# A change to a kernel

A Trainium2 kernel in Tile. Each change is traced through the code before it is run; then its result is given, and at the end why.

## The inputs

From the reference program:

~~~python
D_MODEL = 1024
BATCH = 1
SEQ = 512
DEPTH = 2
N_Q_HEADS = 8
N_KV_HEADS = 2
HEAD_DIM = 64
ATTN_WIDTH = N_Q_HEADS * HEAD_DIM
KV_WIDTH = N_KV_HEADS * HEAD_DIM
WINDOW = 128
ATTN_BLOCK = 128
GMLP_GROUPS = 4
GMLP_GROUP_DIM = 128
GMLP_WIDTH = GMLP_GROUPS * GMLP_GROUP_DIM
CHUNK = 128
SPLITS = (ATTN_WIDTH, KV_WIDTH, KV_WIDTH, ATTN_WIDTH,
          GMLP_WIDTH, GMLP_WIDTH, GMLP_WIDTH, D_MODEL, D_MODEL)
IN_WIDTH = sum(SPLITS)
ALPHA = (2 * DEPTH) ** 0.25
BETA = (8 * DEPTH) ** -0.25
LN_EPS = 1e-5
NSA_HEADS = 8
NSA_GROUPS = 2
NSA_HPG = NSA_HEADS // NSA_GROUPS
CMP_LEN = 32
CMP_STRIDE = 16
CMP_HIDDEN = 256
SEL_BLK = 64
N_SEL = 16
WINDOW_2 = 512
DSA_HEADS = 8
DSA_KV_RANK = 128
IDX_HEADS = 8
IDX_DIM = 64
DSA_TOPK = 256
DIFF_HEADS = 8
DIFF_DIM = 64
D_FF = 4 * D_MODEL
NUM_BUCKETS = 32
MAX_DISTANCE = 128
REL_HEADS = NSA_HEADS + DSA_HEADS
QBLK = 128
N_EVEN = (DEPTH + 1) // 2
N_ODD = DEPTH // 2
ALPHA_2 = (2 * DEPTH) ** 0.25
BETA_2 = (8 * DEPTH) ** -0.25
def setup_inputs(seed=0):
    out = dict(first_inputs(seed))
    for name, value in second_inputs(seed + 1).items():
        if name != "x":
            out[name + "_2"] = value
    return out
def setup_inputs(seed=0):
    import zlib
    import numpy as np
    out = dict(_drawn_inputs(seed))
    spreads = {}
    factors = {'b_in': 8.0,
     'attn_sinks': 8.0,
     'gmlp_ln_g': 8.0,
     'gmlp_ln_b': 8.0,
     'w_spatial': 2.811,
     'b_spatial': 8.0,
     'ada_b_2': 3.633,
     'nsa_pe_k_2': 8.0,
     'nsa_w1_k_2': 3.494,
     'nsa_w2_k_2': 3.588,
     'dsa_kv_norm_2': 8.0,
     'diff_subln_2': 8.0}
    for name, (base, spread) in spreads.items():
        noise = np.random.default_rng([zlib.crc32(name.encode()), seed]).standard_normal(out[name].shape)
        drawn = base * np.exp(spread * noise) if base else spread * noise
        out[name] = __import__('jax').numpy.asarray(drawn.astype(out[name].dtype))
    for name, factor in factors.items():
        out[name] = (out[name] * factor).astype(out[name].dtype)
    return out
~~~

## The kernel

This version passes the check below. Parts that the changes do not touch are left out, as marked.

~~~python
import math
from contextlib import ExitStack
from types import SimpleNamespace
import numpy as np
import concourse.bass as bass
from concourse import mybir
from concourse.masks import make_identity
F32 = mybir.dt.float32
F32R = mybir.dt.float32r
BF16 = mybir.dt.bfloat16
AF = mybir.ActivationFunctionType
ALU = mybir.AluOpType
AX = mybir.AxisListType
PSUM = bass.MemoryType.PSUM
DRAM = bass.MemoryType.DRAM
P = 128
S = 512
NT = S // P
D = 1024
KD = D // P
ALPHA = 4.0 ** 0.25
EPS = 1e-5
NEG = 1e30
def _c(a):
    return np.ascontiguousarray(a)
def fpack(w):
    k, c = w.shape
    return _c(w.reshape(k // P, P, c // P, P).transpose(2, 1, 0, 3).reshape(c // P, P, k))
def bpack(wa, wg):
    def one(w):
        return w.reshape(4, P, -1, P).transpose(2, 1, 0, 3).reshape(-1, P, 512)
    return _c(np.concatenate([one(wa), one(wg)], 2))
def tpack(w, n=512):
    k, c = w.shape
    return _c(w.reshape(k // 256, 2, P, c // n, n).transpose(3, 0, 2, 1, 4).reshape(-1, P, 2 * n))
def cols(v):
    v = v.reshape(-1, P)
    return _c(v.T)
# ... lines 39 to 103 left out
def bucket_table():
    n = np.arange(640) - 127
    nf = np.maximum(n, 1).astype(np.float32)
    large = 16 + (np.log(nf / np.float32(16)) / np.float32(math.log(8)) * np.float32(16)).astype(np.int32)
    b = np.where(n < 16, n, np.minimum(large, 31))
    t = np.zeros((33, 640), np.float32)
    t[:32] = (np.arange(32)[:, None] == b) & (n >= 0)
    t[32] = np.where(n < 0, NEG, 0.0)
    return t
class Ctx:
    def __init__(g, ctx, tc, A):
        nc = tc.nc
        g.tc, g.nc, g.A = tc, nc, A
        pool = lambda name, bufs, **k: ctx.enter_context(tc.tile_pool(name=name, bufs=bufs, **k))
# ... lines 118 to 127 left out
    def psum(g):
        return g.psp.tile([P, 512], F32, tag="ps", name="ps")
    def t2(g, shape=(P, 512), dtype=F32, name="t2"):
        return g.t2p.tile(list(shape), dtype, tag="t2", name=name)
    def k8(g, shape, dtype=F32, name="k8"):
        return g.k8p.tile(list(shape), dtype, tag="k8", name=name)
    def small(g, shape, name, bufs=2):
        return g.sm.tile([P] + list(shape), F32, tag=name, name=name, bufs=bufs)
    def _load(g, j):
        if j < len(g.plan) and j not in g.raws:
            ap, whole = g.plan[j]
            n = ap.shape[-1]
            r = g.rawp.tile([P, 1024], F32, tag="raw", name="raw")
            g.nc.sync.dma_start(r[:, :n], ap)
            g.raws[j] = (r, n, whole)
    def _split(g, j):
        if j < len(g.plan) and j not in g.parts:
            g._load(j)
            r, n, whole = g.raws[j]
            if whole:
                g.parts[j] = r
                return
            t = g.k8([P, 2, 1024], F32R, name="hl")
            g.nc.scalar.copy(t[:, 0, :n], r[:, :n])
            g.nc.vector.tensor_tensor(t[:, 1, :n], r[:, :n], t[:, 0, :n].bitcast(F32), op=ALU.subtract)
            g.parts[j] = t
    def take(g, ap, ahead=2):
        j = g.taken
        want = g.plan[j][0]
        assert (want.tensor.name, want.offset) == (ap.tensor.name, ap.offset), (j, want, ap)
        g.taken += 1
        for i in range(j, j + ahead + 1):
            g._split(i)
        for i in range(j, j + ahead + RAW):
            g._load(i)
        g.raws.pop(j)
        return g.parts.pop(j)
    def spawn(g, gen, rate):
        s = [gen, rate, 0.0]
        g.sides.append(s)
        return s
    def tick(g, cost):
        for s in list(g.sides):
            s[2] = min(s[2] + cost * s[1], 4.0)
            while s[2] > 0:
                c = next(s[0], None)
                if c is None:
                    g.sides.remove(s)
                    break
                if c is BLOCKED:
                    s[2] = 0.0
                    break
                s[2] -= c
    def until(g, s, done):
        while s in g.sides and not done():
            if next(s[0], None) is None:
                g.sides.remove(s)
    def join(g, s, also=0.0):
        while s in g.sides:
            c = next(s[0], None)
            if c is None:
                g.sides.remove(s)
                break
            assert c is not BLOCKED
            if also:
                others = [o for o in g.sides if o is not s]
                keep, g.sides = g.sides, others
                g.tick(c * also)
                g.sides = [o for o in keep if o is s or o in g.sides]
RAW = 4
BLOCKED = "blocked"
MM = 0.216
class Later:
    def __init__(self):
        self.n, self.ev = 0, {}
    def at(self, delay, fn):
        self.ev.setdefault(self.n + delay, []).append((delay, fn))
    def step(self):
        c = 0.05
        todo = self.ev.pop(self.n, [])
        i = 0
        while i < len(todo):
            c += todo[i][1]() or 0.0
            todo += self.ev.pop(self.n, [])
            i += 1
        self.n += 1
        return c
    def run(self, units):
        for u in units:
            if u is BLOCKED:
                yield self.step() if self.ev else BLOCKED
                continue
            self.at(0, lambda: u(self))
            yield self.step()
        while self.ev:
            yield self.step()
def m3(g, out, ah, al, bh, bl, start, stop):
    mm = g.nc.tensor.matmul
    mm(out, ah, bh, start=start, stop=False)
    mm(out, ah, bl, start=False, stop=False)
    mm(out, al, bh, start=False, stop=stop)
def group(g, w, x, kc=KD, base=0, ps=None, cols=slice(0, S), xk=None):
    ps = g.psum() if ps is None else ps
    w4 = w[:, :, base:base + kc * P].rearrange("p a (k m) -> p a k m", k=kc)
    xk = xk or (lambda k: (x[:, 0, k], x[:, 1, k]))
    for k in range(kc):
        xh, xl = xk(k)
        m3(g, ps[:, cols], w4[:, 0, k], w4[:, 1, k], xh[:, cols], xl[:, cols], k == 0, k == kc - 1)
        if k % 2:
            g.tick(6 * MM * (cols.stop - cols.start) / S)
    return ps
def first_groups(g, aps, x, evacs):
    ws = [g.take(ap) for ap in aps]
    pss = [g.psum() for _ in aps]
    for j in range(len(aps)):
        group(g, ws[j], x, ps=pss[j], cols=slice(0, 256))
        if g.pend:
            g.pend.pop(0)()
    while g.pend:
        g.pend.pop(0)()
    for j in range(len(aps)):
        group(g, ws[j], x, ps=pss[j], cols=slice(256, 512))
        evacs[j](pss[j])
def tout(g, w, lhs, evac, n=512, first=0, stride=None, norm=None):
# ... lines 252 to 254 left out
    for h in range(nh):
        last = norm is not None and h == nh - 1
        late = 3 if last else 1
        acc = [g.psum()[:, :n] for _ in range(NT)]
        def step(wt, c, t):
            for k in range(2):
                lh, ll = lhs(t, 2 * c + k)
                m3(g, acc[t], lh, ll, wt[:, 0, k], wt[:, 1, k], 2 * c + k == 0, 2 * c + k == KD - 1)
            g.tick(6 * MM * n / 512)
        def get(c):
            return g.take(w[h * stride + first + c])[:, :, :2 * n].rearrange("p a (k m) -> p a k m", k=2)
# ... lines 266 to 280 left out
def rstd_of(g, var, n=1, mult=None):
    nc = g.nc
    e = g.small([n], "e")
    if mult is None:
        nc.gpsimd.tensor_scalar(e, var, EPS, None, op0=ALU.add)
    else:
        nc.gpsimd.tensor_scalar(e, var, mult, EPS, op0=ALU.mult, op1=ALU.add)
    r = g.small([n], "rs")
    nc.gpsimd.tensor_tensor(r, e, g.mhalf.to_broadcast([P, n]), op=ALU.pow)
    return r
def row(g, dram):
    t = [g.t2(name="row") for _ in range(2)]
    for h in range(2):
        g.nc.sync.dma_start(t[h], dram[h * 512:(h + 1) * 512].partition_broadcast(P))
    return t
class Norm:
    def __init__(n, g, x, cols, grow, brow, out=None):
        n.g, n.x, n.cols, n.grow, n.brow, n.out = g, x, cols, grow, brow, out
        n.st, n.xn = {}, {}
        n.xT = None if out is not None else g.xp.tile([P, 2, KD, S], F32R, tag="xT", name="xT")
    def stats(n, t, h):
        if h == 0:
            n.st[t] = n.g.small([2, 6], "st", bufs=5)
        n.g.nc.vector.bn_stats(n.st[t][:, h], n.x[:, t, h * 512:(h + 1) * 512])
    def start(n, t):
# ... lines 306 to 308 left out
        r = rstd_of(g, mv[:, 1:2])
        nm = g.small([1], "nmr")
        nc.vector.scalar_tensor_tensor(nm, mv[:, 0:1], -1.0, r, op0=ALU.mult, op1=ALU.mult)
        n.xn[t] = [g.t2(name="xn") for _ in range(2)]
        for h in range(2):
            nc.scalar.activation(n.xn[t][h], n.x[:, t, h * 512:(h + 1) * 512], AF.Identity, bias=nm, scale=r)
            if n.out is not None:
                eng = nc.vector
# ... lines 317 to 319 left out
    def features(n, t):
        if n.out is not None:
            return
        g, nc = n.g, n.g.nc
        sc, bc = n.cols
        tok = slice(t * P, (t + 1) * P)
        for h in range(2):
            ps = g.psum()
            full = g.t2(name="full")
            for k in range(4):
                nc.tensor.transpose(ps[:, k * P:(k + 1) * P], n.xn[t][h][:, k * P:(k + 1) * P], g.ident)
            for k in range(4):
                kk = 4 * h + k
                nc.scalar.activation(full[:, k * P:(k + 1) * P], ps[:, k * P:(k + 1) * P], AF.Identity,
                                     bias=bc[:, kk:kk + 1], scale=sc[:, kk:kk + 1])
            f3 = full.rearrange("p (k m) -> p k m", k=4)
            hi, lo = n.xT[:, 0, 4 * h:4 * h + 4, tok], n.xT[:, 1, 4 * h:4 * h + 4, tok]
            nc.vector.tensor_copy(hi, f3)
            nc.vector.tensor_tensor(lo, f3, hi.bitcast(F32), op=ALU.subtract)
    def residual(n):
        if n.out is not None:
            return
        g, nc = n.g, n.g.nc
        for t in range(NT):
            for h in range(2):
                s = slice(h * 512, (h + 1) * 512)
                nc.gpsimd.tensor_tensor(n.xn[t][h], n.xn[t][h], n.grow[h], op=ALU.mult)
                nc.gpsimd.tensor_tensor(n.x[:, t, s], n.xn[t][h], n.brow[h], op=ALU.add)
def ln_rows(g, gd, bd, add=None):
    nc = g.nc
    gr, br = row(g, gd), row(g, bd)
    for h in range(2):
        nc.gpsimd.tensor_scalar(gr[h], gr[h], ALPHA, None, op0=ALU.mult)
        nc.gpsimd.tensor_scalar(br[h], br[h], ALPHA, None, op0=ALU.mult)
    if add is not None:
        a = row(g, add)
        for h in range(2):
            nc.gpsimd.tensor_tensor(br[h], br[h], a[h], op=ALU.add)
    return gr, br
def ln_cols(g, dram):
    t = g.small([2, 8], "lncol")
    g.nc.sync.dma_start(t, dram)
    return t[:, 0], t[:, 1]
def mod_cols(g, gb, sh, sc):
    nc = g.nc
    t = g.small([2, 8], "modc")
    nc.vector.scalar_tensor_tensor(t[:, 0], sc, 1.0, gb[0], op0=ALU.add, op1=ALU.mult)
    nc.vector.scalar_tensor_tensor(t[:, 1], sc, 1.0, gb[1], op0=ALU.add, op1=ALU.mult)
    nc.vector.tensor_tensor(t[:, 1], t[:, 1], sh, op=ALU.add)
    return t[:, 0], t[:, 1]
def softmax(g, ps, w, bias, nm, sm, first=1e25, p=None):
    nc = g.nc
    p = g.t2(name="p")[:, :w] if p is None else p
    nc.vector.tensor_tensor_reduce(out=p, in0=ps, in1=bias, scale=1.0, scalar=first, op0=ALU.add, op1=ALU.min,
                                   accum_out=nm)
    nc.scalar.activation(p, p, AF.Exp, bias=nm, scale=-1.0, accum_out=sm)
    return p
def by_key(g, blocks, act):
    nc = g.nc
    tp = g.psum()
    for b, p in enumerate(blocks):
        nc.tensor.transpose(tp[:, b * P:(b + 1) * P], p, g.ident)
    w = len(blocks) * P
    pT = g.t2(name="pT")
    (nc.scalar.copy if act else nc.vector.tensor_copy)(pT[:, :w], tp[:, :w])
    return pT
def to_features(g, o, hi, lo, col=None):
    nc = g.nc
    ps = g.psum()
    for t in range(NT):
        nc.tensor.transpose(ps[:, t * P:(t + 1) * P], o[:, t], g.ident)
    if col is None:
        nc.scalar.copy(hi, ps)
        nc.vector.tensor_tensor(lo, ps, hi.bitcast(F32), op=ALU.subtract)
    else:
        nc.scalar.activation(hi, ps, AF.Copy, scale=col)
        nc.vector.scalar_tensor_tensor(lo, ps, col, hi.bitcast(F32), op0=ALU.mult, op1=ALU.subtract)
    return 4 * 0.06
def two_parts(g, hi, lo, src):
    g.nc.scalar.copy(hi, src)
    g.nc.vector.tensor_tensor(lo, src, hi.bitcast(F32), op=ALU.subtract)
LOOK = 3
def plan1(A, l):
    wf = A["b1_wf"][l]
    f = lambda *js: [(wf[j], False) for j in js]
    t = lambda w: [(w[j], False) for j in range(w.shape[0])]
    out = f(0, 1, 2, 3, 4, 5) + t(A["b1_wv"][l]) + f(*range(6, 18))
    for c in range(8):
        out += f(18 + 2 * c, 19 + 2 * c) + [(A["b1_wb"][l, c], False)]
    return out + t(A["b1_wo"][l])
def block1_layer(g, l, x, xT, rows, cols):
    nc, A = g.nc, g.A
    wf = A["b1_wf"][l]
    nf = wf.shape[0]
    bcol = g.small([nf], "bcol")
    nc.sync.dma_start(bcol, A["b1_bcol"][l])
    hcol = g.small([nf], "hcol")
    nc.gpsimd.tensor_scalar(hcol, bcol, 0.5, None, op0=ALU.mult)
    brow, gln = row(g, A["b1_brow"][l]), row(g, A["b1_gln"][l])
    sink = g.small([8], "sink")
    nc.sync.dma_start(sink, A["b1_sink"][l].partition_broadcast(P))
    nsink = g.small([8], "nsink")
    nc.gpsimd.tensor_scalar(nsink, sink, -1.0, None, op0=ALU.mult)
    kT, vt = g.t2(name="kT"), g.t2(name="v")
    v = vt.rearrange("p (t c) -> p t c", t=NT)
    q = g.k8([P, 4, S], name="q")
    def ev_k(ps):
        nc.vector.tensor_scalar(kT, ps, bcol[:, 0:1], None, op0=ALU.add)
    def ev_q(c, j):
        return lambda ps: nc.vector.tensor_scalar(q[:, c], ps, bcol[:, j:j + 1], -0.125, op0=ALU.add, op1=ALU.mult)
    first_groups(g, [wf[0], wf[1], wf[2]], xT, [ev_k, ev_q(0, 1), ev_q(1, 2)])
    w = g.take(wf[3]).rearrange("p a (k m) -> p a k m", k=KD)
    ps = g.psum()
    for t in range(NT):
        s = slice(t * P, (t + 1) * P)
        for k in range(KD):
            m3(g, ps[:, s], xT[:, 0, k, s], xT[:, 1, k, s], w[:, 0, k], w[:, 1, k], k == 0, k == KD - 1)
        g.tick(6 * MM)
    nc.vector.tensor_tensor(vt, ps, brow[1], op=ALU.add)
    for c in (2, 3):
        ev_q(c, c + 2)(group(g, g.take(wf[c + 2]), xT))
    vg = g.k8([P, NT, 512], name="vg")
    als = [alibi(g, 0), alibi(g, 1)]
    def ev_vg(t, h, ps):
        nc.vector.tensor_tensor(vg[:, t], ps, brow[0], op=ALU.add)
        nc.scalar.activation(vg[:, t], vg[:, t], AF.Gelu)
    tout(g, A["b1_wv"][l], lambda t, k: (xT[:, 0, k, t * P:(t + 1) * P], xT[:, 1, k, t * P:(t + 1) * P]), ev_vg)
    u = g.k8([P, 4, S], name="u")
    for c in range(4):
        ps = group(g, g.take(wf[6 + c]), xT)
        nc.scalar.activation(u[:, c], ps, AF.Gelu, bias=bcol[:, 6 + c:7 + c])
    y = {}
    attn = g.spawn(Later().run(attend1(g, q, kT, v, sink, nsink, y, als)), 0.45)
    def silu_group(dst, j):
        ps = group(g, g.take(wf[j]), xT)
        th = g.t2(name="th")
        nc.scalar.activation(th, ps, AF.Tanh, bias=hcol[:, j:j + 1], scale=0.5)
        nc.vector.tensor_scalar(dst, ps, bcol[:, j:j + 1], 0.5, op0=ALU.add, op1=ALU.mult)
        nc.vector.scalar_tensor_tensor(dst, th, 1.0, dst, op0=ALU.add, op1=ALU.mult)
    ws = g.t2((P, 4, P), name="ws")
    nc.sync.dma_start(ws, A["b1_ws"][l])
    nc.gpsimd.affine_select(out=ws, in_=ws, pattern=[[0, 4], [1, P]], compare_op=ALU.is_ge, fill=0.0,
                            base=0, channel_multiplier=-1)
    bs = g.t2((P, 4, P), name="bs")
    nc.sync.dma_start(bs.rearrange("p a b -> p (a b)"), A["b1_bs"][l].partition_broadcast(P))
    def vnorm():
        for t in range(NT):
            st = g.small([6], "vst")
            nc.vector.bn_stats(st, vg[:, t])
            mv = g.small([2], "mv")
            nc.vector.bn_aggr(mv, st)
            r = rstd_of(g, mv[:, 1:2])
            nc.vector.tensor_scalar(vg[:, t], vg[:, t], mv[:, 0:1], r, op0=ALU.subtract, op1=ALU.mult)
            nc.gpsimd.tensor_tensor(vg[:, t], vg[:, t], gln[0], op=ALU.mult)
            nc.gpsimd.tensor_tensor(vg[:, t], vg[:, t], gln[1], op=ALU.add)
            yield 1.0
    vn = g.spawn(vnorm(), 0.3)
    za = g.k8([P, 4, S], name="za")
    for c in range(4):
        silu_group(za[:, c], 10 + c)
    zg = g.k8([P, 4, S], name="zg")
    yg = [g.k8([P, 2, 2, S], F32R, name="yg") for _ in range(2)]
    def mix(c):
        nc.gpsimd.tensor_tensor(u[:, c], u[:, c], zg[:, c], op=ALU.mult)
        ps = g.psum()
        for t in range(NT):
            nc.tensor.matmul(ps[:, t * P:(t + 1) * P], vg[:, t, c * P:(c + 1) * P], ws[:, c], start=True, stop=True)
        m = zg[:, c].rearrange("p (t c) -> p t c", t=NT)
        nc.vector.tensor_tensor(m, ps.rearrange("p (t c) -> p t c", t=NT), bs[:, c:c + 1, :].to_broadcast([P, NT, P]), op=ALU.add)
        nc.vector.tensor_tensor(zg[:, c], zg[:, c], u[:, c], op=ALU.mult)
        two_parts(g, yg[c // 2][:, 0, c % 2], yg[c // 2][:, 1, c % 2], zg[:, c])
    for c in range(4):
        silu_group(zg[:, c], 14 + c)
        if c == 0:
            g.join(vn)
        else:
            mix(c - 1)
    g.join(attn)
    mix(3)
    ya = [g.k8([P, 2, 2, S], F32R, name="ya") for _ in range(2)]
    def attn_out(c):
        ps = g.psum()
        for t in range(NT):
            nc.tensor.transpose(ps[:, t * P:(t + 1) * P], y[c][:, t], g.ident)
        nc.vector.tensor_tensor(za[:, c], ps, za[:, c], op=ALU.mult)
        two_parts(g, ya[c // 2][:, 0, c % 2], ya[c // 2][:, 1, c % 2], za[:, c])
    for c in range(3):
        attn_out(c)
    mg = []
    def merge(c, th, w):
        if c % 2 == 0:
            mg.append(g.k8([P, 2, 2, S], F32R, name="mg"))
        for b, yy in enumerate((ya, yg)):
            ps = group(g, w, None, 4, 512 * b, xk=lambda k: (yy[k // 2][:, 0, k % 2], yy[k // 2][:, 1, k % 2]))
            nc.vector.scalar_tensor_tensor(th[b], th[b], 1.0, ps, op0=ALU.add, op1=ALU.mult)
        nc.gpsimd.tensor_tensor(th[0], th[0], th[1], op=ALU.add)
        hi, lo = mg[c // 2][:, 0, c % 2], mg[c // 2][:, 1, c % 2]
        nc.scalar.activation(hi, th[0], AF.Copy, scale=0.5)
        nc.vector.scalar_tensor_tensor(lo, th[0], 0.5, hi.bitcast(F32), op0=ALU.mult, op1=ALU.subtract)
    for c in range(8):
        th = []
        for b in range(2):
            j = 18 + 2 * c + b
            ps = group(g, g.take(wf[j]), xT)
            if c == 0 and b == 0:
                attn_out(3)
            s = g.t2(name="th")
            nc.scalar.activation(s, ps, AF.Tanh, bias=hcol[:, j:j + 1], scale=0.5)
            th.append(s)
        merge(c, th, g.take(A["b1_wb"][l, c]))
    norm = Norm(g, x, cols(), *rows())
    def ev(t, h, ps):
        nc.vector.tensor_tensor(x[:, t, h * 512:(h + 1) * 512], x[:, t, h * 512:(h + 1) * 512], ps, op=ALU.add)
        norm.stats(t, h)
    tout(g, A["b1_wo"][l], lambda t, k: (mg[k // 2][:, 0, k % 2, t * P:(t + 1) * P], mg[k // 2][:, 1, k % 2, t * P:(t + 1) * P]),
         ev, norm=norm)
    return norm.xT
def alibi(g, c):
    nc = g.nc
    al = g.t2((P, 2, 2 * P), name="al")
    for a in range(2):
        nc.sync.dma_start(al[:, a], g.A["c_alibi"])
        nc.gpsimd.tensor_scalar(al[:, a], al[:, a], 2.0 ** -(c + 4 * a + 1), None, op0=ALU.mult)
    return al
def attend1(g, q, kT, v, sink, nsink, y, als):
    nc = g.nc
    for c in range(4):
        if c < 2:
            als.append(alibi(g, c + 2))
        st = SimpleNamespace(nm=g.small([NT, 2], "nm"), sums=g.small([NT, 2], "sums"), pv=g.psum())
        for t in range(NT):
            yield lambda pl: unit1(g, pl, c, t, q, kT, v, sink, nsink, y, als[c], st)
def unit1(g, pl, c, t, q, kT, v, sink, nsink, y, al, st):
    nc = g.nc
    nb = 2 if t else 1
    w = nb * P
    sc = g.psum().rearrange("p (a c) -> p a c", a=2)
    p = g.t2((P, 2, 2 * P), name="p")
    for a in range(2):
        h = c + 4 * a
        r = slice(64 * a, 64 * a + 64)
        nc.tensor.matmul(sc[:, a, :w], q[r, c, t * P:(t + 1) * P], kT[r, (t + 1 - nb) * P:(t + 1) * P],
                         start=True, stop=True)
        softmax(g, sc[:, a, :w], w, al[:, a, 2 * P - w:], st.nm[:, t, a:a + 1], st.sums[:, t, a:a + 1],
                first=nsink[:, h:h + 1], p=p[:, a, :w])
    def s2():
        pT = by_key(g, [p[:, a, b * P:(b + 1) * P] for a in range(2) for b in range(nb)], t % 2)
        pl.at(1, lambda: s3(pT))
        return 2 * nb * 0.06
    def s3(pT):
        for a in range(2):
            for b in range(nb):
                nc.tensor.matmul(st.pv[:, (2 * t + a) * 64:(2 * t + a + 1) * 64],
                                 pT[:, (a * nb + b) * P:(a * nb + b + 1) * P],
                                 v[:, t + 1 - nb + b, a * 64:a * 64 + 64], start=b == 0, stop=b == nb - 1)
        if t == NT - 1:
            es = g.small([NT, 2], "es")
            sk = sink.rearrange("p (a c) -> p c a", a=2)[:, c:c + 1].to_broadcast([P, NT, 2])
            nc.vector.tensor_tensor(es, st.nm, sk, op=ALU.add)
            nc.scalar.activation(es, es, AF.Exp)
            nc.vector.tensor_tensor(es, es, st.sums, op=ALU.add)
            nc.vector.reciprocal(es, es)
            y[c] = g.t2((P, NT, P), name="y")
            nc.vector.tensor_tensor(y[c].rearrange("p t (a d) -> p t a d", a=2),
                                    st.pv.rearrange("p (t a d) -> p t a d", t=NT, a=2),
                                    es.unsqueeze(3).to_broadcast([P, NT, 2, 64]), op=ALU.mult)
        return 2 * nb * 0.11
    pl.at(LOOK, s2)
    return 2 * w * 4 / 2400
def start(g):
    nc, A = g.nc, g.A
    g.ident = g.const.tile([P, P], F32, name="ident")
    make_identity(nc, g.ident)
    g.identb = g.const.tile([P, P], BF16, name="identb")
    nc.gpsimd.tensor_copy(g.identb, g.ident)
    g.mhalf = g.const.tile([P, 1], F32, name="mhalf")
    nc.gpsimd.memset(g.mhalf, -0.5)
    xT = g.xp.tile([P, 2, KD, S], F32R, tag="xT", name="xT")
    for k in range(4):
        raw = g.k8([P, 2, S], name="rawx")
        nc.sync.dma_start(raw, A["xT"][:, 2 * k:2 * k + 2])
        nc.scalar.copy(xT[:, 0, 2 * k:2 * k + 2], raw)
        nc.vector.tensor_tensor(xT[:, 1, 2 * k:2 * k + 2], raw, xT[:, 0, 2 * k:2 * k + 2].bitcast(F32), op=ALU.subtract)
        if k < RAW:
            g._load(k)
    return xT
def residual0(g, x):
    nc, A = g.nc, g.A
    for t in range(NT):
        nc.sync.dma_start(x[:, t], A["x"][:, t])
    b = row(g, A["b1_rows"][0, 0])
    for t in range(NT):
        for h in range(2):
            s = slice(h * 512, (h + 1) * 512)
            nc.gpsimd.tensor_scalar(x[:, t, s], x[:, t, s], ALPHA, None, op0=ALU.mult)
            nc.gpsimd.tensor_tensor(x[:, t, s], x[:, t, s], b[h], op=ALU.add)
def ada_start(g):
    nc, A = g.nc, g.A
    c = g.const.tile([P, 8], F32, name="cact")
    nc.sync.dma_start(c, A["c_col"])
    th = g.const.tile([P, 8], F32, name="cth")
    nc.scalar.activation(th, c, AF.Tanh, scale=0.5)
    nc.vector.tensor_scalar(th, th, 1.0, 0.5, op0=ALU.add, op1=ALU.mult)
    nc.vector.tensor_tensor(c, c, th, op=ALU.mult)
    g.cact = c
    g.ones = g.const.tile([P, 1], F32, name="ones")
    nc.gpsimd.memset(g.ones, 1.0)
    g.adab = g.const.tile([P, 2, 48], F32, name="adab")
    nc.sync.dma_start(g.adab, A["ada_bcol"])
    g.adac = g.const.tile([P, 2, 4, 8], F32, name="adac")
    g.grow = {(l, i): g.dr.tile([1, D], F32, name=f"grow{l}{i}") for l in range(2) for i in range(2)}
def ada(g, l):
    nc, A = g.nc, g.A
    def load(n):
        j, k = divmod(n, KD)
        r = g.t2(name="adar")
        nc.sync.dma_start(r, A["ada_w"][l, k * P:(k + 1) * P, j * 512:(j + 1) * 512])
        return r
    rs = [load(0), load(1)]
    for j in range(12):
        acc = g.t2(name="acc")
        piece, half = j // 2, j % 2
        if piece in (2, 5):
            b = g.t2((1, 512), name="adab")
            nc.sync.dma_start(b, A["ada_b"][l:l + 1, j * 512:(j + 1) * 512])
        for k in range(KD):
            r = rs.pop(0)
            if k == 0:
                nc.vector.tensor_scalar(acc, r, g.cact[:, 0:1], None, op0=ALU.mult)
            else:
                nc.vector.scalar_tensor_tensor(acc, r, g.cact[:, k:k + 1], acc, op0=ALU.mult, op1=ALU.add)
            if j * KD + k + 2 < 12 * KD:
                rs.append(load(j * KD + k + 2))
            yield 1.0
        yield 1.0
        ps = g.psum()
        if piece in (2, 5):
            nc.tensor.matmul(ps[0:1, :], g.ones, acc, start=True, stop=True)
            nc.vector.scalar_tensor_tensor(b, ps[0:1, :], 1.0, b, op0=ALU.add, op1=ALU.add)
            nc.sync.dma_start(g.grow[l, piece // 3][:, half * 512:(half + 1) * 512], b)
        else:
            for m in range(4):
                nc.tensor.matmul(ps[:, m:m + 1], acc[:, m * P:(m + 1) * P], g.ones, start=True, stop=True)
            c = {0: 0, 1: 1, 3: 2, 4: 3}[piece]
            nc.vector.tensor_tensor(g.adac[:, l, c, half * 4:half * 4 + 4], ps[:, 0:4],
                                    g.adab[:, l, piece * 8 + half * 4:piece * 8 + half * 4 + 4], op=ALU.add)
        yield 1.0
def chain(first, done, then):
    yield from first
    done.add(True)
    yield from then
def bias_vectors(g):
    nc, A = g.nc, g.A
    w = g.const.tile([33, 16], F32, name="rb")
    nc.gpsimd.memset(w[32:33], 1.0)
    nc.sync.dma_start(w[0:32], A["rel_bias"])
    nc.vector.tensor_scalar(w[0:32], w[0:32], -1.0, None, op0=ALU.mult)
    g.bvec = g.dr.tile([16, 640], F32, name="bvec")
    for h in range(2):
        oh = g.t2((33, 320), name="oh")
        nc.sync.dma_start(oh, A["c_bucket"][:, h * 320:(h + 1) * 320])
        ps = g.psum()
        nc.tensor.matmul(ps[0:16, 0:320], w, oh, start=True, stop=True)
        s = g.t2((16, 320), name="bvs")
        nc.vector.tensor_copy(s, ps[0:16, 0:320])
        nc.sync.dma_start(g.bvec[:, h * 320:(h + 1) * 320], s)
def bias_tile(g, h):
    t = g.t2(name="bt")
    src = bass.AP(tensor=g.bvec.tensor, offset=g.bvec.offset + h * 640, ap=[[1, P], [1, 512]])
    g.nc.sync.dma_start(t, src)
    return t
def bias_cols(t, first, n, step=1):
    c = t[:, 511 - first:512 - first]
    return bass.AP(tensor=c.tensor, offset=c.offset, ap=[list(c.ap[0]), [-step, n]])
def plan_even(A):
    f = lambda *js: [(A["ev_wf"][j], False) for j in js]
    t = lambda w, whole=False: [(w[j], whole) for j in range(w.shape[0])]
    return (f(0, 1, 2, 3) + t(A["ev_wt"]) + t(A["nsa_w1k"], True) + t(A["nsa_w1v"], True) + f(4, 5, 6, 10, 7, 11, 8, 12, 9, 13, 14, 15, 16)
            + t(A["ev_wo"]))
def by_token(xT):
    return lambda t, k: (xT[:, 0, k, t * P:(t + 1) * P], xT[:, 1, k, t * P:(t + 1) * P])
def even_mixer(g, xT):
    nc, A = g.nc, g.A
    wf = A["ev_wf"]
    vv = g.k8([P, 4, 512], name="vv")
    ks, kw = vv[:, 0], vv[:, 1]
    vs, vw = vv[:, 2].rearrange("p (t c) -> p t c", t=NT), vv[:, 3].rearrange("p (t c) -> p t c", t=NT)
    blocks = {}
    def ev_c(s):
        def ev(ps):
            blocks[s] = blocks_of(g, ps, s)
        return ev
    first_groups(g, [wf[0], wf[1], wf[2]], xT,
                 [lambda ps: nc.scalar.copy(ks, ps), lambda ps: nc.vector.tensor_copy(kw, ps), ev_c("k")])
    ev_c("v")(group(g, g.take(wf[3]), xT))
    ckv = g.t2((P, NT, P), name="ckv")
    gates = g.small([NT, 8, 3], "gates", 1)
    iw = g.small([NT, 8], "iw", 1)
    ss = g.small([NT], "ss")
    def ev(t, h, ps):
        nc.vector.tensor_copy(vs[:, t], ps[:, 0:128])
        nc.scalar.copy(vw[:, t], ps[:, 128:256])
        nc.vector.tensor_copy(ckv[:, t], ps[:, 256:384])
        junk = g.t2(name="junk")
        nc.scalar.activation(junk[:, :P], ps[:, 256:384], AF.Square, accum_out=ss[:, t:t + 1])
        nc.scalar.activation(gates[:, t].rearrange("p h b -> p (h b)"), ps[:, 384:408], AF.Tanh, scale=0.5)
        nc.vector.tensor_scalar(iw[:, t], ps[:, 408:416], 8 ** -0.5 * 64 ** -0.5, None, op0=ALU.mult)
# ... lines 727 to 740 left out
    def q_group(c, j):
        q[c] = g.t2(name="q")
        nc.scalar.mul(q[c], group(g, g.take(wf[j]), xT), -0.125)
    q_group(0, 4)
    ps = g.psum()
    for b in range(2):
        nc.tensor.matmul(ps[:, 0:62], w2k[:, b], hk[:, b], start=b == 0, stop=b == 1)
    nc.vector.tensor_copy(kc[0:64, 0:31], ps[0:64, 0:31])
    nc.scalar.copy(kc[64:128, 0:31], ps[64:128, 31:62])
    ps = g.psum()
    for a in range(2):
        for b in range(2):
            nc.tensor.matmul(ps[0:31, a * 64:a * 64 + 64], hv[:, b, a * 31:a * 31 + 31], w2v[:, b], start=b == 0, stop=b == 1)
    nc.vector.tensor_copy(vc[0:31], ps[0:31, 0:128])
    oT = []
    nsa = g.spawn(Later().run(nsa_units(g, q, ks, kw, vs, vw, kc, vc, gates, oT)), 0.7)
    ik = g.t2(name="ik")
    nc.scalar.copy(ik, group(g, g.take(wf[5]), xT))
    isc = {t: g.t2(name="isc") for t in range(1, NT)}
    idx = [(c, a, t) for c in range(4) for a in range(2) for t in range(1, NT)]
    pend = []
    def idx_unit(iq, c, a, t):
        w = (t + 1) * P
        r = slice(64 * a, 64 * a + 64)
        ps = g.psum()
        nc.tensor.matmul(ps[:, :w], iq[r, t * P:(t + 1) * P], ik[r, :w], start=True, stop=True)
        rel = g.t2(name="rel")
        nc.scalar.activation(rel[:, :w], ps[:, :w], AF.Relu)
        h = 2 * c + a
        if h == 0:
            nc.vector.tensor_scalar(isc[t][:, :w], rel[:, :w], iw[:, t, 0:1], None, op0=ALU.mult)
        else:
            nc.vector.scalar_tensor_tensor(isc[t][:, :w], rel[:, :w], iw[:, t, h:h + 1], isc[t][:, :w],
                                           op0=ALU.mult, op1=ALU.add)
        g.tick(w * 4 / 2400)
    for c in range(4):
        iq = g.t2(name="iq")
        nc.vector.tensor_copy(iq, group(g, g.take(wf[6 + c]), xT))
        for a in range(2):
            for t in range(1, NT):
                idx_unit(iq, c, a, t)
        if c < 3:
            q_group(c + 1, 10 + c)
    for t in range(1, NT):
        nc.gpsimd.affine_select(out=isc[t][:, t * P:(t + 1) * P], in_=isc[t][:, t * P:(t + 1) * P], pattern=[[-1, P]],
                                compare_op=ALU.is_ge, fill=-1e30, base=0, channel_multiplier=1)
    masks = {}
    topk = g.spawn(top_k(g, isc, masks), 1.0)
    wuk, wuv = g.t2(name="wuk"), g.t2(name="wuv")
    nc.sync.dma_start(wuk, A["dsa_wuk"])
    nc.sync.dma_start(wuv, A["dsa_wuv"])
    dq = {}
    def dq_group(c):
        dq[c] = g.t2(name="dq")
        nc.scalar.mul(dq[c], group(g, g.take(wf[13 + c]), xT), -0.125)
    ckT = g.t2(name="ckT")
    ps = g.psum()
    for t in range(NT):
        nc.tensor.transpose(ps[:, t * P:(t + 1) * P], ckv[:, t], g.ident)
    nc.vector.tensor_copy(ckT, ps)
    dq_group(0)
    dk = g.k8([P, 4, S], name="dk")
    for c in range(4):
        ps = g.psum()
        nc.tensor.matmul(ps, wuk[:, c * P:(c + 1) * P], ckT, start=True, stop=True)
        nc.scalar.copy(dk[:, c], ps)
        g.tick(0.85)
    dv = g.k8([P, NT, 512], name="dv")
    for t in range(NT):
        ps = g.psum()
        nc.tensor.matmul(ps, ckT[:, t * P:(t + 1) * P], wuv, start=True, stop=True)
        nc.vector.tensor_copy(dv[:, t], ps)
        g.tick(0.85)
    for c in range(1, 4):
        dq_group(c)
    g.join(nsa, also=1.0)
    g.join(topk)
    dsa = g.spawn(Later().run(dsa_units(g, dq, dk, dv, masks, oT)), 1.0)
    g.join(dsa)
    return oT
def blocks_of(g, ps, s):
    nc = g.nc
    qt = g.k8([P, 2, 16, 64], name="qt")[:, 0]
    for par in range(2):
        for a in range(2):
            src = ps[a * 64:a * 64 + 64, par:par + 1]
            src = bass.AP(tensor=src.tensor, offset=src.offset, ap=[list(src.ap[0]), [2, 16], [16, 31]])
            dst = qt[par * 64:par * 64 + 64, :, a * 31:a * 31 + 31]
            if par:
                nc.scalar.copy(dst, src)
            else:
                nc.vector.tensor_copy(dst, src)
    pe = g.small([16], "pe")
    nc.sync.dma_start(pe, g.A["nsa_pe" + s])
    nc.vector.tensor_copy(qt[:, :, 62], pe)
    return qt
def compress(g, qt, s):
    nc, A = g.nc, g.A
    hid = [g.psum(), g.psum()]
    for c in range(4):
        w1 = g.take(A["nsa_w1" + s][c]).rearrange("p (a b) -> p a b", a=4)
        for j in range(4):
            for b in range(2):
                nc.tensor.matmul(hid[b][:, :63], w1[:, j, b * P:(b + 1) * P], qt[:, 4 * c + j, :63],
                                 start=c + j == 0, stop=c == 3 and j == 3)
    out = g.small([2, 62], "cmp" + s, 1)
    pb = g.small([2], "peb")
    for b in range(2):
        nc.vector.tensor_copy(pb[:, b:b + 1], hid[b][:, 62:63])
        nc.scalar.activation(out[:, b], hid[b][:, :62], AF.Gelu_apprx_tanh, bias=pb[:, b:b + 1])
    return out
def top_k(g, isc, masks):
    nc = g.nc
    for t in range(1, NT):
        w = (t + 1) * P
        acc = isc[t]
        for _ in range(16):
            m8 = g.small([8], "m8")
            nc.vector.max(m8, acc[:, :w])
            nc.vector.match_replace(out=acc[:, :w], in_to_replace=m8, in_values=acc[:, :w], imm_value=-3e38)
            yield 1.2
        masks[t] = g.t2((P, 512), BF16, name="tm")
        nc.vector.tensor_scalar(masks[t][:, :w], acc[:, :w], -2e38, 2.0 ** 100, op0=ALU.is_gt, op1=ALU.mult)
        yield 0.3
def new_part(g, oT):
    oT.append(g.k8([P, 2, 2, S], F32R, name="oT"))
def nsa_units(g, q, ks, kw, vs, vw, kc, vc, gates, oT):
    nc = g.nc
    bts = [[bias_tile(g, 0), bias_tile(g, 4)]]
    for c in range(4):
        while c not in q:
            yield BLOCKED
        if c < 3:
            bts.append([bias_tile(g, c + 1), bias_tile(g, c + 5)])
        if c % 2 == 0:
            new_part(g, oT)
        st = SimpleNamespace(sums=g.small([3, NT, 2], "sums6"), nm=g.small([3, NT, 2], "nm6"), o=g.t2((P, NT, P), name="o"),
                             bt=bts[c], q=q[c], part=(oT[c // 2][:, 0, c % 2], oT[c // 2][:, 1, c % 2]))
        st.gates = gates.rearrange("p t (a c) b -> p b t a c", a=2)[:, :, :, :, c]
        for b in range(3):
            st.pv = pv = g.psum()
            for a in range(2):
                if b == 0:
                    yield lambda pl: cmp_unit(g, pl, st, pv, a, kc, vc)
                else:
                    for t in range(NT):
                        yield lambda pl: nsa_unit(g, pl, st, pv, a, b, t, *((ks, vs) if b == 1 else (kw, vw)))
def nsa_branch(g, pl, st, pv, b):
    nc = g.nc
    s = st.sums[:, b]
    nc.vector.tensor_scalar(s, s, 1e-30, None, op0=ALU.max)
    nc.vector.reciprocal(s, s)
    nc.vector.tensor_tensor(s, s, st.gates[:, b], op=ALU.mult)
    o = st.o if b == 0 else g.t2((P, NT, P), name="ob")
    nc.vector.tensor_tensor(o.rearrange("p t (a d) -> p t a d", a=2), pv.rearrange("p (t a d) -> p t a d", t=NT, a=2),
                            s.unsqueeze(3).to_broadcast([P, NT, 2, 64]), op=ALU.mult)
    if b:
        (nc.gpsimd if b == 1 else nc.vector).tensor_tensor(st.o, st.o, o, op=ALU.add)
    if b == 2:
        pl.at(2, lambda: to_features(g, st.o, *st.part))
def cmp_unit(g, pl, st, pv, a, kc, vc):
    nc = g.nc
    r = slice(64 * a, 64 * a + 64)
    ps = g.psum()
    p = g.t2((P, NT, P), name="p")
    for t in range(NT):
        n = 8 * t + 7
        nc.tensor.matmul(ps[:, t * 32:t * 32 + n], st.q[r, t * P:(t + 1) * P], kc[r, :n], start=True, stop=True)
        softmax(g, ps[:, t * 32:t * 32 + n], n, bias_cols(st.bt[a], 415 - 128 * t, n, 16), st.nm[:, 0, t, a:a + 1],
                st.sums[:, 0, t, a:a + 1], p=p[:, t, :n])
    def s2():
        tp = g.psum()
        pT = g.t2(name="pT")
        for t in range(NT):
            n = 8 * t + 7
            nc.tensor.transpose(tp[:n, t * P:(t + 1) * P], p[:, t, :n], g.ident)
            nc.vector.tensor_copy(pT[:n, t * P:(t + 1) * P], tp[:n, t * P:(t + 1) * P])
        pl.at(1, lambda: s3(pT))
        return 4 * 0.06
    def s3(pT):
        for t in range(NT):
            n = 8 * t + 7
            nc.tensor.matmul(pv[:, (2 * t + a) * 64:(2 * t + a + 1) * 64], pT[:n, t * P:(t + 1) * P],
                             vc[:n, a * 64:a * 64 + 64], start=True, stop=True)
        if a == 1:
            nsa_branch(g, pl, st, pv, 0)
        return 4 * 0.11
    pl.at(LOOK, s2)
    return 4 * 0.1
def nsa_unit(g, pl, st, pv, a, b, t, k, v):
    nc = g.nc
    r = slice(64 * a, 64 * a + 64)
    w = (t + 1) * P
    ps = g.psum()
    nc.tensor.matmul(ps[:, :w], st.q[r, t * P:(t + 1) * P], k[r, :w], start=True, stop=True)
    p = softmax(g, ps[:, :w], w, bias_cols(st.bt[a], 512 - w, w), st.nm[:, b, t, a:a + 1], st.sums[:, b, t, a:a + 1])
    def s2():
        pT = by_key(g, [p[:, n * P:(n + 1) * P] for n in range(t + 1)], b == 1)
        pl.at(1, lambda: s3(pT))
        return (t + 1) * 0.06
    def s3(pT):
        for n in range(t + 1):
            nc.tensor.matmul(pv[:, (2 * t + a) * 64:(2 * t + a + 1) * 64], pT[:, n * P:(n + 1) * P],
                             v[:, n, a * 64:a * 64 + 64], start=n == 0, stop=n == t)
        if a == 1 and t == NT - 1:
            nsa_branch(g, pl, st, pv, b)
        return (t + 1) * 0.11
    pl.at(LOOK, s2)
    return w * 4 / 2400
def dsa_units(g, q, k, v, masks, oT):
    nc = g.nc
    bts = [[bias_tile(g, 8), bias_tile(g, 9)]]
    for c in range(4):
        if c < 3:
            bts.append([bias_tile(g, 8 + 2 * (c + 1) + a) for a in range(2)])
        if c % 2 == 0:
            new_part(g, oT)
        st = SimpleNamespace(sums=g.small([NT, 2], "sums"), nm=g.small([NT, 2], "nm"), pv=g.psum(), bt=bts[c], q=q[c],
                             k=k[:, c], part=(oT[2 + c // 2][:, 0, c % 2], oT[2 + c // 2][:, 1, c % 2]))
        for a in range(2):
            for t in range(NT):
                yield lambda pl: dsa_unit(g, pl, st, c, a, t, v, masks)
def dsa_unit(g, pl, st, c, a, t, v, masks):
    nc = g.nc
    r = slice(64 * a, 64 * a + 64)
    w = (t + 1) * P
    h = 2 * c + a
    ps = g.psum()
    nc.tensor.matmul(ps[:, :w], st.q[r, t * P:(t + 1) * P], st.k[r, :w], start=True, stop=t == 0)
    if t:
        nc.tensor.matmul(ps[:, :w], g.identb, masks[t][:, :w], start=False, stop=True)
    p = softmax(g, ps[:, :w], w, bias_cols(st.bt[a], 512 - w, w), st.nm[:, t, a:a + 1], st.sums[:, t, a:a + 1])
    def s2():
        pT = by_key(g, [p[:, n * P:(n + 1) * P] for n in range(t + 1)], t % 2)
        pl.at(1, lambda: s3(pT))
        return (t + 1) * 0.06
    def s3(pT):
        for n in range(t + 1):
            nc.tensor.matmul(st.pv[:, (2 * t + a) * 64:(2 * t + a + 1) * 64], pT[:, n * P:(n + 1) * P],
                             v[:, n, h * 64:h * 64 + 64], start=n == 0, stop=n == t)
        if a == 1 and t == NT - 1:
            s = st.sums
            nc.vector.tensor_scalar(s, s, 1e-30, None, op0=ALU.max)
            nc.vector.reciprocal(s, s)
            o = g.t2((P, NT, P), name="o")
            nc.vector.tensor_tensor(o.rearrange("p t (a d) -> p t a d", a=2),
                                    st.pv.rearrange("p (t a d) -> p t a d", t=NT, a=2),
                                    s.unsqueeze(3).to_broadcast([P, NT, 2, 64]), op=ALU.mult)
            pl.at(2, lambda: to_features(g, o, *st.part))
        return (t + 1) * 0.11
    pl.at(LOOK, s2)
    return w * 4 / 2400 + 0.1
LAMBDA_INIT = 0.8 - 0.6 * math.exp(-0.3 * 1)
def plan_odd(A):
    f = lambda *js: [(A["od_wf"][j], False) for j in js]
    t = lambda w: [(w[j], False) for j in range(w.shape[0])]
    return f(0, 1, 2) + t(A["od_wv"]) + f(*range(3, 16)) + t(A["od_wo"])
def odd_mixer(g, xT):
    nc, A = g.nc, g.A
    wf = A["od_wf"]
    lam = g.t2((P, 4, 64), name="lam")
    nc.sync.dma_start(lam.rearrange("p a b -> p (a b)"), A["diff_lam"].partition_broadcast(P))
    l4 = lam.rearrange("p (a b) c -> p a b c", a=2)
    nc.vector.tensor_tensor(l4[:, :, 0], l4[:, :, 0], l4[:, :, 1], op=ALU.mult)
    ls = g.small([2], "ls")
    nc.vector.tensor_reduce(ls, l4[:, :, 0], axis=AX.X, op=ALU.add)
    nc.scalar.activation(ls, ls, AF.Exp)
    nlam = g.small([1], "nlam", 1)
    nc.vector.tensor_tensor(nlam, ls[:, 1:2], ls[:, 0:1], op=ALU.subtract)
    nc.vector.tensor_scalar(nlam, nlam, -LAMBDA_INIT, None, op0=ALU.add)
    sub = g.small([1], "sub", 1)
    nc.sync.dma_start(sub, A["diff_subln"])
    nc.vector.tensor_scalar(sub, sub, 1.0 - LAMBDA_INIT, None, op0=ALU.mult)
    q, k = {}, {}
    def ev_q(h):
        def ev(ps):
            q[h] = g.t2(name="q")
            nc.scalar.mul(q[h], ps, -0.125)
        return ev
    def ev_k(h):
        def ev(ps):
            k[h] = g.t2(name="k")
            nc.vector.tensor_copy(k[h], ps)
        return ev
    first_groups(g, [wf[0], wf[1], wf[2]], xT, [ev_q(0), ev_k(0), ev_q(1)])
    v = [g.k8([P, NT, 512], name="v") for _ in range(2)]
    def ev(t, h, ps):
        (nc.scalar.copy if t % 2 else nc.vector.tensor_copy)(v[h][:, t], ps)
    tout(g, A["od_wv"], by_token(xT), ev)
    oT = []
    diff = g.spawn(Later().run(diff_units(g, q, k, v, nlam, sub, oT)), 0.85)
    for j in range(3, 16):
        (ev_k if j % 2 else ev_q)(j // 2)(group(g, g.take(wf[j]), xT))
    g.join(diff)
    return oT
def diff_units(g, q, k, v, nlam, sub, oT):
    bts = [[bias_tile(g, 0), bias_tile(g, 1)]]
    for h in range(8):
        while h not in k:
            yield BLOCKED
        if h < 7:
            bts.append([bias_tile(g, 2 * h + 2 + m) for m in range(2)])
        if h % 2 == 0:
            new_part(g, oT)
        st = SimpleNamespace(sums=g.small([NT, 2], "sums"), nm=g.small([NT, 2], "nm"), ss=g.small([NT], "ss"), pv=g.psum(),
                             bt=bts[h], q=q[h], k=k[h], part=(oT[h // 2][:, 0, h % 2], oT[h // 2][:, 1, h % 2]))
        for t in range(NT):
            yield lambda pl: diff_unit(g, pl, st, h, t, v[h // 4], nlam, sub)
def diff_unit(g, pl, st, h, t, v, nlam, sub):
    nc = g.nc
    w = (t + 1) * P
    p = []
    for m in range(2):
        r = slice(64 * m, 64 * m + 64)
        ps = g.psum()
        nc.tensor.matmul(ps[:, :w], st.q[r, t * P:(t + 1) * P], st.k[r, :w], start=True, stop=True)
        p.append(softmax(g, ps[:, :w], w, bias_cols(st.bt[m], 512 - w, w), st.nm[:, t, m:m + 1], st.sums[:, t, m:m + 1]))
    def s1():
        s = st.sums[:, t]
        nc.vector.reciprocal(s, s)
        nc.vector.tensor_tensor(s[:, 1:2], s[:, 1:2], nlam, op=ALU.mult)
        nc.scalar.activation(p[1], p[1], AF.Copy, scale=s[:, 1:2])
        nc.vector.scalar_tensor_tensor(p[0], p[0], s[:, 0:1], p[1], op0=ALU.mult, op1=ALU.add)
    def s2():
        pT = by_key(g, [p[0][:, n * P:(n + 1) * P] for n in range(t + 1)], True)
        pl.at(1, lambda: s3(pT))
        return (t + 1) * 0.06
    def s3(pT):
        for n in range(t + 1):
            nc.tensor.matmul(st.pv[:, t * P:(t + 1) * P], pT[:, n * P:(n + 1) * P], v[:, n, (h % 4) * P:(h % 4 + 1) * P],
                             start=n == 0, stop=n == t)
        junk = g.t2(name="junk")
        nc.scalar.activation(junk[:, :P], st.pv[:, t * P:(t + 1) * P], AF.Square, accum_out=st.ss[:, t:t + 1])
        if t == NT - 1:
            rs = rstd_of(g, st.ss, NT, 1.0 / 128)
            o = g.t2((P, NT, P), name="o")
            nc.vector.tensor_tensor(o, st.pv.rearrange("p (t d) -> p t d", t=NT), rs.unsqueeze(2).to_broadcast([P, NT, P]), op=ALU.mult)
            pl.at(2, lambda: to_features(g, o, *st.part, sub))
        return (t + 1) * 0.22
# ... lines 1080 to 1082 left out
def mixer_out(g, wname, oT, x, l, cols, rows):
# ... lines 1084 to 1086 left out
    def ev(t, h, ps):
        s = slice(h * 512, (h + 1) * 512)
        tmp = g.t2(name="tmp")
        nc.vector.tensor_tensor(tmp, ps, g1[h], op=ALU.mult)
        nc.vector.tensor_tensor(x[:, t, s], x[:, t, s], tmp, op=ALU.add)
        norm.stats(t, h)
# ... lines 1093 to 1095 left out
def plan_mlp(A, l):
    out = []
    for qr in range(4):
        out += [(A["mlp_w1"][l, 8 * qr + f], False) for f in range(8)]
        out += [(A["mlp_w2"][l, 16 * h + 4 * qr + c], False) for h in range(2) for c in range(4)]
    return out
def mlp(g, l, x, xT, cols, rows, out=None):
# ... lines 1103 to 1105 left out
    for qr in range(4):
        hid = []
        def ev_h(f):
            def ev(ps):
                if f % 2 == 0:
                    hid.append(g.k8([P, 2, 2, S], F32R, name="hid"))
                r = g.t2(name="r")
                nc.scalar.activation(r, ps, AF.Relu)
                nc.vector.tensor_tensor(r, r, r, op=ALU.mult)
                two_parts(g, hid[f // 2][:, 0, f % 2], hid[f // 2][:, 1, f % 2], r)
            return ev
# ... lines 1117 to 1123 left out
        def ev(t, h, ps):
            s = slice(h * 512, (h + 1) * 512)
            tmp = g.t2(name="tmp")
            nc.vector.tensor_tensor(tmp, ps, g2[h], op=ALU.mult)
            (nc.vector if norm else nc.gpsimd).tensor_tensor(x[:, t, s], x[:, t, s], tmp, op=ALU.add)
            if norm:
                norm.stats(t, h)
# ... lines 1131 to 1133 left out
def program(tc, A, out):
    with ExitStack() as ctx:
# ... lines 1136 to 1139 left out
        x = g.xp.tile([P, NT, D], F32, tag="x", name="x")
        ada_start(g)
        def first_cols():
            return ln_cols(g, A["b1_lncol"][0])
        def rows0():
            return ln_rows(g, A["b1_rows"][0, 1], A["b1_rows"][0, 2], A["b1_rows"][1, 0])
# ... lines 1146 to 1149 left out
        def cols1():
            g.until(mod, lambda: done)
            return mod_cols(g, ln_cols(g, A["b1_lncol"][1]), g.adac[:, 0, 0], g.adac[:, 0, 1])
# ... lines 1153 to 1160 left out
                def cols3():
                    g.join(mod)
                    return mod_cols(g, ln_cols(g, A["b2_lncol"][0, 1]), g.adac[:, 1, 0], g.adac[:, 1, 1])
# ... lines 1164 to 1166 left out
def kernel(**inputs):
    import concourse.bacc as bacc
    import concourse.tile as tile
    from concourse.bass_utils import run_bass_kernel_spmd
    arrays = layout({n: np.asarray(a) for n, a in inputs.items()})
    nc = bacc.Bacc("TRN2", target_bir_lowering=False, num_devices=1)
    A = {n: nc.dram_tensor(f"in_{n}", a.shape, F32, kind="ExternalInput").ap() for n, a in arrays.items()}
    out = nc.dram_tensor("out", (S, D), F32, kind="ExternalOutput").ap()
    with tile.TileContext(nc) as tc:
        program(tc, A, out)
    r = run_bass_kernel_spmd(nc, [{f"in_{n}": a for n, a in arrays.items()}], core_ids=[0])
    return np.asarray(r.results[0]["out"]).reshape(1, S, D)
~~~

## The check

Each version is built for the chip and then run in the instruction-level simulator with its race detector on. The run must end, and the outputs must be finite and agree with the reference within bounds. A version can fail by a data race, a semaphore race, a deadlock, NaN or inf, wrong values, a read of memory that it has not written, or a refusal by the build. The simulator fills memory that was never written with NaN and refuses most reads of bytes that still belong to an earlier tile. Tile gives a tile its slot at its first write; tiles of one tag take their slots in the order in which the code first writes them, while other ready work may be reordered; a deadlock over slots is found when the kernel is built.

## Change 1, to the kernel above

~~~diff
--- before.py
+++ after.py
@@ -556,10 +556,11 @@
     sc = g.psum().rearrange("p (a c) -> p a c", a=2)
     p = g.t2((P, 2, 2 * P), name="p")
     for a in range(2):
-        h = c + 4 * a
         r = slice(64 * a, 64 * a + 64)
         nc.tensor.matmul(sc[:, a, :w], q[r, c, t * P:(t + 1) * P], kT[r, (t + 1 - nb) * P:(t + 1) * P],
                          start=True, stop=True)
+    for a in range(2):
+        h = c + 4 * a
         softmax(g, sc[:, a, :w], w, al[:, a, 2 * P - w:], st.nm[:, t, a:a + 1], st.sums[:, t, a:a + 1],
                 first=nsink[:, h:h + 1], p=p[:, a, :w])
     def s2():
@@ -906,6 +907,8 @@
     for t in range(NT):
         n = 8 * t + 7
         nc.tensor.matmul(ps[:, t * 32:t * 32 + n], st.q[r, t * P:(t + 1) * P], kc[r, :n], start=True, stop=True)
+    for t in range(NT):
+        n = 8 * t + 7
         softmax(g, ps[:, t * 32:t * 32 + n], n, bias_cols(st.bt[a], 415 - 128 * t, n, 16), st.nm[:, 0, t, a:a + 1],
                 st.sums[:, 0, t, a:a + 1], p=p[:, t, :n])
     def s2():
@@ -914,6 +917,8 @@
         for t in range(NT):
             n = 8 * t + 7
             nc.tensor.transpose(tp[:n, t * P:(t + 1) * P], p[:, t, :n], g.ident)
+        for t in range(NT):
+            n = 8 * t + 7
             nc.vector.tensor_copy(pT[:n, t * P:(t + 1) * P], tp[:n, t * P:(t + 1) * P])
         pl.at(1, lambda: s3(pT))
         return 4 * 0.06
~~~

### Trace

1. The diff, in order.
   - `unit1`: both score matmuls, a=0 and a=1, now come before both `softmax` calls. They share `sc`, one `ps` bank viewed as [128, 2, 256]. `h` moves to the second loop.
   - `cmp_unit`, scores: four matmuls into `ps` columns t*32 onward, then four softmaxes into `p[:, t, :n]`.
   - `cmp_unit`, `s2`: four transposes into `tp`, then four copies into `pT`.
   - No tile, tag, shape or buffer count changes.

2. Names and indices. In `unit1`, `h = c + 4 * a` is used only by `first=nsink[:, h:h + 1]`, which moved with it; for c=3, a=1 it is 7 of 8. In `cmp_unit`, `n = 8 * t + 7` is recomputed in each loop: 7, 15, 23, 31. Each softmax therefore reads exactly the columns its matmul wrote: 0:7, 32:47, 64:87, 96:127. These close.

3. Does a later `start=True` lose an earlier score? At t=1 in `unit1`, w=256: a=0 writes columns 0:256 and a=1 writes 256:512. By the Trainium skill's PSUM page, the opening matmul clears written bits over the bank in its quadrants and leaves the data alone. Neither region accumulates afterwards, so the values of a=0 survive. `mix` already reads four such regions after four `start=True, stop=True` matmuls. The same holds for `ps` in `cmp_unit`. As a value question this closes.

4. Slots. In `unit1`, `sc` is first written by the a=0 matmul and `p` by the a=0 softmax, as before. `cmp_unit` likewise writes `ps`, then `p`; `s2` writes `tp`, then `pT`. First-write order inside tags `ps` and `t2` is unchanged, and no new tile is held. No slot cycle arises from the printed lines.

5. The two matmuls in `unit1` as TensorE receives them, c=0, t=0: nb=1, w=128.
   - a=0: `q[0:64, 0, 0:128]` with `kT[0:64, 0:128]`, output `sc[:, 0, :128]`. K=64, row strips 0-63, bank bytes 0-511.
   - a=1: `q[64:128, 0, 0:128]` with `kT[64:128, 0:128]`, output `sc[:, 1, :128]`. K=64, row strips 64-127, bank bytes 1024-1535.
   
   Both write all 128 partitions of the same bank. They use different row tiles of one tiling mode. Middle trip t=1 has w=256 and fills the bank; t=3 is the same.

6. What orders these two writes? Before the change, the a=0 softmax stood between them: `tensor_tensor_reduce` read `sc[:, 0, :w]` on VectorE. Being another engine on the same bank, it waited for matmul 0 and matmul 1 waited for it. That read indirectly kept the row tiles apart. Now the a=1 matmul follows the a=0 matmul with no VectorE access of this bank between them, and both have the same ready operands. Only the TensorE queue remains.

7. Is queue order enough here? The Trainium skill's PSUM page says different row tiles cannot access one bank at the same time, that software must synchronize them, and that two such writes into one bank and quadrant raise the collision error at four or more fp32 columns. The TensorE page says packed matmuls in different row groups start about 4 ns apart and overlap, though they finish in order. With 128 or 256 columns per matmul, the overlap is long. Tile adds only queue order between two TensorE instructions. The suspicion stands: an unordered bank conflict, from the first `unit1`.

8. `cmp_unit` scores under the same question. `r = slice(64 * a, 64 * a + 64)` is fixed by the unit's one `a`, so all four matmuls use the same row tile. Units a=0 and a=1 call `g.psum()` separately, and two live tiles do not share a bank. The softmaxes then read a finished bank through a cross-engine wait. No fault here.

9. `s2` transposes. Each reads `p[:, t, :n]` over all 128 partitions, so the contraction uses the full array rows and no row tiles differ. Outputs lie in `tp[:n, t*128:(t+1)*128]`. The copies read only `[:n]`, which was written. `s3` reads `pT[:n, ...]` for the same n. It closes.

10. Comparison sites for step 7: `idx_unit` and `nsa_unit` use one row half per `ps`. `dsa_unit` follows a K=64 matmul with the K=128 `g.identb` one, whose rows overlap the first tile rather than standing apart from it. None of these gives the pattern of step 5.

11. Weighing. Values, slots, indices and both `cmp_unit` hunks hold. The one fault is in `unit1`: adjacent writes from row tiles 0 and 64 to one bank, with their separating read moved away. It arises in all sixteen units, first in layer 0 attention. The forecast is a PSUM bank conflict reported as a race; the remaining doubt is whether the detector models row-tile concurrency.

Verdict before the run: it fails with a data race (chance of passing: 24 in 100).

### Result

The version failed with a data race.

~~~text
PsumBankConflict: PSUM bank conflict (core 0): PE WRITE(ps_898) and the earlier PE WRITE(ps_898) both use PSUM bank 7, partitions 0-31, and nothing orders them: the earlier instruction is PE instruction #499 and engine PE is only synchronized with PE instructions through #464. PSUM collision: two Tensor Engine matmuls from different row tiles (stationary operands at SBUF partitions 0 and 64, tiling mode 64x128) write the same PSUM bank quadrant (partitions 0-127 and 0-127) without ordering. The PE array runs different row tiles of one tiling mode concurrently; on trn2 this is NRT error 1004 (PSUM_COLLISION) at 4 or more fp32 columns per matmul and silently wrong sums at 1-2 columns.
Prior Instruction I-900 :  PE Matmult out=[dt.float32@ps_898_set:[[512, 128], [1, 128]]] in=[dt.float32@kT_170_set:[[512, 64], [1, 128]], dt.float32@q_172_set:[[2048, 64], [1, 128]]] start_tensor_calc=True stop_tensor_calc=True tile_size=(64, 128) tile_position=(0, 0) 
Current Instruction I-901 :  PE Matmult out=[dt.float32@ps_898_set+256:[[512, 128], [1, 128]]] in=[dt.float32@kT_170_set+32768:[[512, 64], [1, 128]], dt.float32@q_172_set+131072:[[2048, 64], [1, 128]]] start_tensor_calc=True stop_tensor_calc=True tile_size=(64, 128) tile_position=(64, 0)  update:S[PE_49]+=8
~~~

## Trying a fix

Steps 5 to 7 found it: I-900 and I-901 are the a=0 and a=1 score matmuls, row tiles (0, 0) and (64, 0), both writing ps_898, at offsets 0 and 256 of bank 7. Each row tile needs its own PSUM tile, which keeps the new matmul order.

~~~diff
--- before.py
+++ after.py
@@ -554,13 +554,13 @@
     nb = 2 if t else 1
     w = nb * P
-    sc = g.psum().rearrange("p (a c) -> p a c", a=2)
+    sc = [g.psum() for _ in range(2)]
     p = g.t2((P, 2, 2 * P), name="p")
     for a in range(2):
         r = slice(64 * a, 64 * a + 64)
-        nc.tensor.matmul(sc[:, a, :w], q[r, c, t * P:(t + 1) * P], kT[r, (t + 1 - nb) * P:(t + 1) * P],
+        nc.tensor.matmul(sc[a][:, :w], q[r, c, t * P:(t + 1) * P], kT[r, (t + 1 - nb) * P:(t + 1) * P],
                          start=True, stop=True)
     for a in range(2):
         h = c + 4 * a
-        softmax(g, sc[:, a, :w], w, al[:, a, 2 * P - w:], st.nm[:, t, a:a + 1], st.sums[:, t, a:a + 1],
+        softmax(g, sc[a][:, :w], w, al[:, a, 2 * P - w:], st.nm[:, t, a:a + 1], st.sums[:, t, a:a + 1],
                 first=nsink[:, h:h + 1], p=p[:, a, :w])
     def s2():
~~~

Two live tiles never share a bank, so both score matmuls may overlap. The cost is one more `ps` slot per unit. The long-lived banks beside them are one `group` accumulator and one `st.pv`; with a `tp` that makes five, likely within the pool, whose line is left out. Each score tile has its reader later in the same unit, so no slot cycle is expected. The `cmp_unit` hunks keep one row tile per bank. Chance of passing: 91 in 100.

The patched version passed the check.

The pass confirms that separate score tiles end the race and that the slots suffice, though the pool's size was a guess at a left-out line; the patched version was not run on a chip. It cures the fault without added order: the matmuls stay adjacent and may overlap. It gives up one more `ps` slot per unit. The `cmp_unit` hunks ran only together with it. The printed code shows no other place to mend.

## Why change 1 failed

The deciding rule is in the message and in the Trainium skill's PSUM page: different row tiles may not write one bank at the same time, disjoint columns included, and software must order them. TensorE queue order does not. In the kernel before the change, the a=0 `softmax` read the bank on VectorE between the matmuls, and Tile's same-bank ordering across engines kept them apart. The fault is real on the chip too: the page measured error 1004 for such writes.

The trace in hindsight. The forecast was right. Steps 5 to 7 decided it, and they hold. The sixteen units of step 11 are the 4 values of c times 4 of t in one layer. The result settles the doubt left in step 11: the detector does model row-tile concurrency. The patched version keeps both `cmp_unit` loop splits and passed the check, which agrees with steps 8 and 9.

To carry over. When a change leaves two matmuls that write one PSUM bank and quadrant with nothing but queue order between them, compare the start partitions of their stationary operands and their tiling modes: different row tiles of one tiling mode need separate PSUM banks or quadrants, or a wait or an explicit drain between them, even for disjoint columns.
